# Start-up phase of the shifted-matmul kernel rebuilt on TensorE: history handling, first-iteration sums, weight differences, PSUM pool layout and the final store

A Trainium2 kernel in Tile, reviewed for correctness before it was run.

## The reference

~~~python
import numpy as np
def setup_inputs():
    B, S, D, K = 8, 4096, 512, 8
    return {
        "x": np.random.randn(B, S, D).astype(np.float32),
        "kernel": np.random.randn(K, D, D).astype(np.float32),
    }
def reference(x, kernel):
    B, S, D = x.shape
    K = kernel.shape[0]
    out = np.zeros_like(x)
    for k in range(K):
        if k == 0:
            shifted = x
        else:
            shifted = np.concatenate([np.zeros((B, k, D), dtype=np.float32), x[:, :-k, :]], axis=1)
        out += np.matmul(shifted, kernel[k])
    return out.astype(np.float32)
import numpy as _np_drawn
_drawn = setup_inputs
def setup_inputs():
    _np_drawn.random.seed(254267279)
    return _drawn()
~~~

## The kernel before

This version passed the check below.

~~~python
from contextlib import ExitStack
import concourse.bass as bass
import concourse.tile as tile
from concourse import bass_utils, mybir
from concourse._compat import with_exitstack
from concourse.masks import make_identity
LO, HI, MID = 0, 1, 2
@with_exitstack
def kernel_body(
    ctx: ExitStack,
    tc: tile.TileContext,
    x: bass.AP,
    kernel: bass.AP,
    out: bass.AP,
):
    nc = tc.nc
    B, S, D = x.shape
    K = kernel.shape[0]
    P = 128
    DC = D // P
    RUN = B * S // P
    G = S // RUN
    NIT = RUN // K
    assert K == 8 and D == 512 and S % RUN == 0 and RUN % K == 0
    bf = mybir.dt.bfloat16
    f32 = mybir.dt.float32
    ADD = mybir.AluOpType.add
    SUB = mybir.AluOpType.subtract
    MUL = mybir.AluOpType.mult
    PSUM = bass.MemoryType.PSUM
    xr = x.rearrange("b (g t) d -> (b g) t d", t=RUN)
    orr = out.rearrange("b (g t) d -> (b g) t d", t=RUN)
    kr = kernel.rearrange("k (c p) d -> p c k d", p=P)
    wpool = ctx.enter_context(tc.tile_pool(name="w", bufs=1))
    spool = ctx.enter_context(tc.tile_pool(name="s", bufs=1))
    xpool = ctx.enter_context(tc.tile_pool(name="x", bufs=2))
    ctx.enter_context(tc.manual_schedule())
    ident = spool.tile([P, P], bf, name="ident")
    make_identity(nc, ident)
    zero = spool.tile([P, D], bf, name="zero")
    nc.vector.memset(zero, 0.0)
    W = {}
    for a in (LO, HI, MID):
        for b_ in (LO, HI, MID):
            for c_ in (LO, HI, MID):
                W[a, b_, c_] = wpool.tile([P, DC, D], bf, name=f"w{a}{b_}{c_}")
    XT = spool.tile([P, K, D], bf, name="XT")
    D4 = spool.tile([P, K, D], bf, name="D4")
    D42 = spool.tile([P, K, D], bf, name="D42")
    D421 = spool.tile([P, K, D], bf, name="D421")
    D41 = spool.tile([P, 4, D], bf, name="D41")
    D2 = spool.tile([P, 5, D], bf, name="D2")
    D21 = spool.tile([P, 4, D], bf, name="D21")
    D1 = spool.tile([P, 2, D], bf, name="D1")
    F2 = spool.tile([P, 5, D], bf, name="F2")
    F21 = spool.tile([P, 4, D], bf, name="F21")
    F1 = spool.tile([P, 2, D], bf, name="F1")
    F0 = spool.tile([P, D], bf, name="F0")
    def tt(o, a, b, op):
        nc.vector.tensor_tensor(out=o, in0=a, in1=b, op=op)
    def load_x(i, h):
        xin = xpool.tile([P, 4, D], bf, name="xin")
        nc.gpsimd.dma_start(out=xin, in_=xr[:, K * i + 4 * h:K * i + 4 * h + 4, :])
        return xin
    def transpose_x(xin, h):
        nc.sync.dma_start_transpose(
            out=XT[:, 4 * h:4 * h + 4, :].rearrange("p j (c m) -> p (j c) m", m=P),
            in_=xin.rearrange("p j d -> p (j d)"))
    def pairs(z):
        return z.rearrange("p (a b) d -> p a (b d)", b=2)
    def prep_m():
        tt(D1[:, 0:2], XT[:, 7::-7], XT[:, 0:2], ADD)
        tt(pairs(D2[:, 1:5]), pairs(XT)[:, 3::-3], pairs(XT)[:, 0:2], ADD)
    def prep_d27():
        tt(D2[:, 0], XT[:, 5], XT[:, 7], ADD)
    def prep_d21():
        tt(D21[:, 0:4], D2[:, 0:4], D2[:, 1:5], ADD)
    def prep_d4(h):
        a, b = (XT[:, 4:8], XT[:, 0:4]) if h == LO else (XT[:, 0:4], XT[:, 4:8])
        tt(D4[:, 4 * h:4 * h + 4], a, b, ADD)
    def prep_d41(h):
        if h == LO:
            tt(D41[:, 0:2], D4[:, 7::-7], D4[:, 0:2], ADD)
        else:
            tt(D41[:, 2:4], D4[:, 3:5], D4[:, 4:6], ADD)
    def prep_d42(h):
        if h == LO:
            tt(pairs(D42)[:, 0:2], pairs(D4)[:, 3::-3], pairs(D4)[:, 0:2], ADD)
        else:
            tt(D42[:, 4:8], D4[:, 2:6], D4[:, 4:8], ADD)
    def prep_d421(h):
        if h == LO:
            tt(D421[:, 0:4:2], D42[:, 7:0:-6], D42[:, 0:4:2], ADD)
            tt(D421[:, 1:4:2], D42[:, 0:4:2], D42[:, 1:4:2], ADD)
        else:
            tt(D421[:, 4:8], D42[:, 3:7], D42[:, 4:8], ADD)
    nc.vector.memset(D421, 0.0)
    xi = [load_x(0, 0)]
    for b in range(B):
        nc.gpsimd.dma_start(out=D421[b * G + 1:(b + 1) * G, 1:8],
                            in_=xr[b * G:(b + 1) * G - 1, RUN - 7:RUN, :])
    def load_w(tap):
        n = K - 1 - tap
        nc.gpsimd.dma_start(out=W[n >> 2, n >> 1 & 1, n & 1], in_=kr[:, :, tap, :])
    def mid_a(b_, c_):
        tt(W[MID, b_, c_], W[HI, b_, c_], W[LO, b_, c_], SUB)
    def mid_b(a, c_):
        tt(W[a, MID, c_], W[a, HI, c_], W[a, LO, c_], SUB)
    def mid_c(a, b_):
        tt(W[a, b_, MID], W[a, b_, LO], W[a, b_, HI], SUB)
    for tap in (6, 4, 7, 5):
        load_w(tap)
    xi.append(load_x(0, 1))
    for tap in (2, 0, 3, 1):
        load_w(tap)
    with tc.tile_pool(name="t", bufs=1, space=PSUM) as tpool:
        H = tpool.tile([P, K, D], bf, name="hist")
        T = tpool.tile([P, K, D], bf, name="xt0")
        def transpose_pe(o, src, ts_):
            for t in ts_:
                for c in range(DC):
                    nc.tensor.transpose(o[:, t, c * P:(c + 1) * P],
                                        src[:, t % src.shape[1], c * P:(c + 1) * P], ident)
        transpose_pe(T, xi[0], range(0, 4))
        transpose_pe(H, D421, range(0, 8))
        nc.scalar.copy(out=XT[:, 0:4], in_=T[:, 0:4])
        nc.scalar.copy(out=F0, in_=T[:, 0])
        hs = D421[:, 4:8]
        nc.scalar.copy(out=hs, in_=H[:, 4:8])
        tt(D4[:, 5:8], H[:, 1:4], hs[:, 1:4], ADD)
        tt(D4[:, 0:4], hs, XT[:, 0:4], ADD)
        prep_d41(LO)
        mid_b(LO, HI)
        tt(D42[:, 7], D4[:, 5], D4[:, 7], ADD)
        prep_d42(LO)
        mid_c(LO, LO)
        prep_d421(LO)
        mid_b(LO, LO)
        mid_c(LO, MID)
        mid_c(LO, HI)
        transpose_pe(T, xi[1], range(4, 8))
        nc.scalar.copy(out=XT[:, 4:8], in_=T[:, 4:8])
        tt(F1[:, 0], hs[:, 3], XT[:, 0], ADD)
        tt(F1[:, 1], XT[:, 0], XT[:, 1], ADD)
        tt(F2[:, 0], hs[:, 1], hs[:, 3], ADD)
        tt(F2[:, 1:3], hs[:, 2:4], XT[:, 0:2], ADD)
        tt(F2[:, 3:5], XT[:, 0:2], XT[:, 2:4], ADD)
        tt(F21, F2[:, 0:4], F2[:, 1:5], ADD)
        prep_d4(HI)
        prep_d41(HI)
        prep_d42(HI)
        prep_d421(HI)
        prep_d27()
    xi = [load_x(1, 0), load_x(1, 1)]
    ppool = ctx.enter_context(tc.tile_pool(name="p", bufs=3, space=PSUM))
    qpool = ctx.enter_context(tc.tile_pool(name="q", bufs=1, space=PSUM))
    for k in range(4):
        pw = ppool.tile([P, 2, D], f32, name="pp") if k else qpool.tile([P, 2, D], f32, name="qq")
        for h in range(2):
            nc.tensor.matmul(pw[:, h], lhsT=ident, rhs=zero, start=True, stop=True)
    mpool = ctx.enter_context(tc.tile_pool(name="m", bufs=2))
    cpool = ctx.enter_context(tc.tile_pool(name="c", bufs=2))
    ypool = ctx.enter_context(tc.tile_pool(name="y", bufs=4))
    def product(bank, comp, w, start):
        for c in range(DC):
            nc.tensor.matmul(bank, lhsT=comp[:, c * P:(c + 1) * P], rhs=w[:, c, :],
                             start=start and c == 0, stop=c == DC - 1,
                             skip_group_check=True)
    class Node:
        pass
    def streams(i, a):
        if a == MID and i == 0:
            return (F0, [F1[:, 0], F1[:, 1]], [F2[:, 1], F2[:, 3]],
                    [F21[:, j] for j in range(4)])
        if a == MID:
            return (XT[:, 0], [D1[:, 0], D1[:, 1]], [D2[:, 1], D2[:, 3]],
                    [D21[:, j] for j in range(4)])
        o = 4 * a
        return (D4[:, o], [D41[:, 2 * a], D41[:, 2 * a + 1]], [D42[:, o], D42[:, o + 2]],
                [D421[:, o + j] for j in range(4)])
    def node_a1(i, a):
        n = Node()
        n.i, n.a, n.s = i, a, streams(i, a)
        n.q = qpool.tile([P, 2, D], f32, name="qq")
        product(n.q[:, 1], n.s[1][1], W[a, MID, HI], True)
        nc.scalar.copy(out=n.q[:, 0], in_=n.q[:, 1])
        n.p = {}
        return n
    def node_a0u(n):
        product(n.q[:, 0], n.s[1][0], W[n.a, MID, LO], False)
        product(n.q[:, 1], n.s[0], W[n.a, MID, MID], False)
    def node_seed(n):
        for b_ in range(2):
            n.p[b_] = ppool.tile([P, 2, D], f32, name="pp")
            if b_ == LO:
                nc.scalar.copy(out=n.p[b_][:, 1], in_=n.q[:, 1])
            else:
                nc.scalar.mul(out=n.p[b_][:, 1], in_=n.q[:, 1], mul=-1.0)
        n.dts = cpool.tile([P, D], f32, name="dts")
        nc.scalar.copy(out=n.dts, in_=n.q[:, 0])
    def node_v(n, b_):
        p = n.p[b_]
        product(p[:, 1], n.s[2][b_], W[n.a, b_, MID], False)
        if b_ == LO:
            tt(p[:, 0], n.dts, p[:, 1], SUB)
        else:
            nc.vector.scalar_tensor_tensor(out=p[:, 0], in0=p[:, 1], scalar=-1.0,
                                           in1=n.dts, op0=MUL, op1=SUB)
    ms = {}
    def node_l(n, b_, j):
        product(n.p[b_][:, j], n.s[3][2 * b_ + j], W[n.a, b_, j], False)
    def store(i, a, b_, y):
        t0 = K * i + 4 * a + 2 * b_
        nc.sync.dma_start(out=orr[:, t0:t0 + 2, :], in_=y)
    first = {}
    def node_e(n, b_):
        p = n.p[b_]
        if n.i == 0 and n.a == MID:
            for a in (LO, HI):
                y = first[a, b_]
                tt(y, y, p, ADD if a == LO else SUB)
                store(0, a, b_, y)
        elif n.a == MID:
            ms[b_] = mpool.tile([P, 2, D], f32, name="ms")
            nc.scalar.copy(out=ms[b_], in_=p)
        else:
            y = ypool.tile([P, 2, D], f32, name="y")
            if n.i == 0:
                nc.scalar.copy(out=y, in_=p)
                first[n.a, b_] = y
            else:
                tt(y, p, ms[b_], ADD if n.a == LO else SUB)
                store(n.i, n.a, b_, y)
    order = [(0, LO), (0, HI), (0, MID)]
    order += [(i, a) for i in range(1, NIT) for a in (MID, LO, HI)]
    nodes = [node_a1(*order[0])]
    node_a0u(nodes[0])
    node_seed(nodes[0])
    node_v(nodes[0], 0)
    node_v(nodes[0], 1)
    for k, (i, a) in enumerate(order):
        cur = nodes[k]
        stage = k % 3
        more = i + 1 < NIT
        if stage == 0 and more:
            transpose_x(xi[0], 0)
        node_l(cur, 0, LO)
        node_l(cur, 0, HI)
        if k < 2:
            node_l(cur, 1, LO)
            node_l(cur, 1, HI)
            node_e(cur, 0)
            if k == 0:
                mid_b(HI, HI)
                mid_c(HI, LO)
                mid_b(HI, LO)
                mid_c(HI, MID)
                mid_c(HI, HI)
                nodes.append(node_a1(*order[1]))
            else:
                mid_a(LO, HI)
                mid_a(HI, HI)
                mid_b(MID, HI)
                mid_a(LO, LO)
                mid_a(HI, LO)
                mid_b(MID, LO)
                mid_c(MID, MID)
                mid_c(MID, LO)
                mid_c(MID, HI)
                nodes.append(node_a1(*order[2]))
            node_e(cur, 1)
        nxt = nodes[k + 1] if k + 1 < len(order) else None
        if nxt:
            node_a0u(nxt)
        if k >= 2:
            node_l(cur, 1, LO)
            node_e(cur, 0)
        if nxt:
            node_seed(nxt)
        if stage == 0:
            if i:
                prep_d421(LO)
                prep_d41(HI)
        elif stage == 1:
            if more:
                prep_m()
            if i:
                prep_d421(HI)
        elif more:
            prep_d41(LO)
            prep_d42(LO)
            prep_d21()
        if nxt:
            node_v(nxt, 0)
            node_v(nxt, 1)
        if stage == 0:
            if i:
                prep_d42(HI)
                prep_d27()
        elif more:
            prep_d4(LO if stage == 1 else HI)
        if k >= 2:
            node_l(cur, 1, HI)
        if 1 <= k and k + 2 < len(order):
            nodes.append(node_a1(*order[k + 2]))
        if k >= 2:
            node_e(cur, 1)
        if stage == 1 and more:
            transpose_x(xi[1], 1)
            if i + 2 < NIT:
                xi = [load_x(i + 2, 0), load_x(i + 2, 1)]
_INS = ['x', 'kernel']
_OUTS = [((8, 4096, 512), 'float32')]
def kernel(**inputs):
    import numpy as _np
    import concourse.bacc as _bacc
    import concourse.tile as _tile
    from concourse import mybir as _mybir
    from concourse.bass_utils import run_bass_kernel_spmd as _run
    nc = _bacc.Bacc("TRN2", target_bir_lowering=False, num_devices=1)
    arrays, args = {}, []
    for name in _INS:
        a = _np.ascontiguousarray(inputs[name])
        if a.dtype.kind in "iu":
            a = a.astype(_np.int64)
        arrays[f"in_{name}_dram"] = a
        args.append(nc.dram_tensor(f"in_{name}_dram", a.shape, _mybir.dt.from_np(a.dtype), kind="ExternalInput").ap())
    for i, (shape, dtype) in enumerate(_OUTS):
        dt = _mybir.dt.from_np(_np.dtype(dtype))
        args.append(nc.dram_tensor(f"out_{i}_dram", shape, dt, kind="ExternalOutput").ap())
    with _tile.TileContext(nc) as tc:
        kernel_body(tc, *args)
    r = _run(nc, [arrays], core_ids=[0])
    got = tuple(r.results[0][f"out_{i}_dram"] for i in range(len(_OUTS)))
    return got[0]
~~~

## The change

The change shortens the time before the main product stream begins. History rows come in with two wide DMAs instead of eight small ones. Batch-start rows are dropped by an identity matrix whose batch-start columns are zero, and the first iteration's shifted sums are built directly on TensorE by accumulating transposes in PSUM. Two weight differences also move to TensorE, through an identity and a negated identity. PSUM becomes four named bank pairs used for the whole kernel, with dummy matmuls that warm the array and restore the written-bits, and the very last store is split over two DMA queues.

~~~diff
--- before.py
+++ after.py
@@ -34,12 +34,8 @@
     wpool = ctx.enter_context(tc.tile_pool(name="w", bufs=1))
     spool = ctx.enter_context(tc.tile_pool(name="s", bufs=1))
     xpool = ctx.enter_context(tc.tile_pool(name="x", bufs=2))
     ctx.enter_context(tc.manual_schedule())
-    ident = spool.tile([P, P], bf, name="ident")
-    make_identity(nc, ident)
-    zero = spool.tile([P, D], bf, name="zero")
-    nc.vector.memset(zero, 0.0)
     W = {}
     for a in (LO, HI, MID):
         for b_ in (LO, HI, MID):
             for c_ in (LO, HI, MID):
@@ -51,9 +47,9 @@
     D41 = spool.tile([P, 4, D], bf, name="D41")
     D2 = spool.tile([P, 5, D], bf, name="D2")
     D21 = spool.tile([P, 4, D], bf, name="D21")
     D1 = spool.tile([P, 2, D], bf, name="D1")
-    F2 = spool.tile([P, 5, D], bf, name="F2")
+    F2 = spool.tile([P, 2, D], bf, name="F2")
     F21 = spool.tile([P, 4, D], bf, name="F21")
     F1 = spool.tile([P, 2, D], bf, name="F1")
     F0 = spool.tile([P, D], bf, name="F0")
     def tt(o, a, b, op):
@@ -93,72 +89,104 @@
             tt(D421[:, 0:4:2], D42[:, 7:0:-6], D42[:, 0:4:2], ADD)
             tt(D421[:, 1:4:2], D42[:, 0:4:2], D42[:, 1:4:2], ADD)
         else:
             tt(D421[:, 4:8], D42[:, 3:7], D42[:, 4:8], ADD)
-    nc.vector.memset(D421, 0.0)
-    xi = [load_x(0, 0)]
-    for b in range(B):
-        nc.gpsimd.dma_start(out=D421[b * G + 1:(b + 1) * G, 1:8],
-                            in_=xr[b * G:(b + 1) * G - 1, RUN - 7:RUN, :])
+    ppool = ctx.enter_context(tc.tile_pool(name="p", bufs=1, space=PSUM))
+    def pair(k):
+        return ppool.tile([P, 2, D], f32, name=f"pp{k}")
+    H = D421
+    nc.gpsimd.dma_start(out=H[1:P, 4:8], in_=xr[0:P - 1, RUN - 4:RUN, :])
+    x0 = [load_x(0, 0)]
+    nc.gpsimd.dma_start(out=H[1:P, 1:4], in_=xr[0:P - 1, RUN - 7:RUN - 4, :])
+    ident = spool.tile([P, P], bf, name="ident")
+    make_identity(nc, ident)
+    identh = spool.tile([P, P], bf, name="identh")
+    nc.gpsimd.tensor_copy(out=identh, in_=ident)
+    nc.gpsimd.memset(identh[:, 0:P:G], 0.0)
+    identn = spool.tile([P, P], bf, name="identn")
+    nc.gpsimd.tensor_scalar_mul(out=identn, in0=ident, scalar1=-1.0)
+    zero = spool.tile([P, D], bf, name="zero")
+    nc.vector.memset(zero, 0.0)
+    nc.vector.memset(H[0:1], 0.0)
     def load_w(tap):
         n = K - 1 - tap
         nc.gpsimd.dma_start(out=W[n >> 2, n >> 1 & 1, n & 1], in_=kr[:, :, tap, :])
     def mid_a(b_, c_):
-        tt(W[MID, b_, c_], W[HI, b_, c_], W[LO, b_, c_], SUB)
+        return W[MID, b_, c_], W[HI, b_, c_], W[LO, b_, c_]
     def mid_b(a, c_):
-        tt(W[a, MID, c_], W[a, HI, c_], W[a, LO, c_], SUB)
+        return W[a, MID, c_], W[a, HI, c_], W[a, LO, c_]
     def mid_c(a, b_):
-        tt(W[a, b_, MID], W[a, b_, LO], W[a, b_, HI], SUB)
+        return W[a, b_, MID], W[a, b_, LO], W[a, b_, HI]
+    def by_dve(o, u, v):
+        tt(o, u, v, SUB)
+    def by_pe(o, u, v, prs):
+        for h in range(2):
+            pw = pair(prs[h])
+            for k in range(2):
+                nc.tensor.matmul(pw[:, k], lhsT=ident, rhs=u[:, 2 * h + k], start=True, stop=False)
+                nc.tensor.matmul(pw[:, k], lhsT=identn, rhs=v[:, 2 * h + k], start=False, stop=True)
+            nc.scalar.copy(out=o[:, 2 * h:2 * h + 2], in_=pw)
     for tap in (6, 4, 7, 5):
         load_w(tap)
-    xi.append(load_x(0, 1))
+    x0.append(load_x(0, 1))
     for tap in (2, 0, 3, 1):
         load_w(tap)
-    with tc.tile_pool(name="t", bufs=1, space=PSUM) as tpool:
-        H = tpool.tile([P, K, D], bf, name="hist")
-        T = tpool.tile([P, K, D], bf, name="xt0")
-        def transpose_pe(o, src, ts_):
-            for t in ts_:
-                for c in range(DC):
-                    nc.tensor.transpose(o[:, t, c * P:(c + 1) * P],
-                                        src[:, t % src.shape[1], c * P:(c + 1) * P], ident)
-        transpose_pe(T, xi[0], range(0, 4))
-        transpose_pe(H, D421, range(0, 8))
-        nc.scalar.copy(out=XT[:, 0:4], in_=T[:, 0:4])
-        nc.scalar.copy(out=F0, in_=T[:, 0])
-        hs = D421[:, 4:8]
-        nc.scalar.copy(out=hs, in_=H[:, 4:8])
-        tt(D4[:, 5:8], H[:, 1:4], hs[:, 1:4], ADD)
-        tt(D4[:, 0:4], hs, XT[:, 0:4], ADD)
-        prep_d41(LO)
-        mid_b(LO, HI)
-        tt(D42[:, 7], D4[:, 5], D4[:, 7], ADD)
-        prep_d42(LO)
-        mid_c(LO, LO)
-        prep_d421(LO)
-        mid_b(LO, LO)
-        mid_c(LO, MID)
-        mid_c(LO, HI)
-        transpose_pe(T, xi[1], range(4, 8))
-        nc.scalar.copy(out=XT[:, 4:8], in_=T[:, 4:8])
-        tt(F1[:, 0], hs[:, 3], XT[:, 0], ADD)
-        tt(F1[:, 1], XT[:, 0], XT[:, 1], ADD)
-        tt(F2[:, 0], hs[:, 1], hs[:, 3], ADD)
-        tt(F2[:, 1:3], hs[:, 2:4], XT[:, 0:2], ADD)
-        tt(F2[:, 3:5], XT[:, 0:2], XT[:, 2:4], ADD)
-        tt(F21, F2[:, 0:4], F2[:, 1:5], ADD)
-        prep_d4(HI)
-        prep_d41(HI)
-        prep_d42(HI)
-        prep_d421(HI)
-        prep_d27()
-    xi = [load_x(1, 0), load_x(1, 1)]
-    ppool = ctx.enter_context(tc.tile_pool(name="p", bufs=3, space=PSUM))
-    qpool = ctx.enter_context(tc.tile_pool(name="q", bufs=1, space=PSUM))
-    for k in range(4):
-        pw = ppool.tile([P, 2, D], f32, name="pp") if k else qpool.tile([P, 2, D], f32, name="qq")
+    def fill(pw):
         for h in range(2):
             nc.tensor.matmul(pw[:, h], lhsT=ident, rhs=zero, start=True, stop=True)
+    def transpose_pe(src, k):
+        o = pair(k).bitcast(bf).rearrange("p a (b d) -> p (a b) d", b=2)
+        for t in range(4):
+            for c in range(DC):
+                nc.tensor.transpose(o[:, t, c * P:(c + 1) * P], src[:, t, c * P:(c + 1) * P], ident)
+        return o
+    def x_at(t):
+        return (x0[0][:, t], ident) if t >= 0 else (H[:, 8 + t], identh)
+    def sums_pe(k, *sums):
+        pw = pair(k)
+        for h, ts_ in enumerate(sums):
+            for c in range(DC):
+                for n, t in enumerate(ts_):
+                    src, idt = x_at(t)
+                    nc.tensor.matmul(pw[:, h, c * P:(c + 1) * P], lhsT=src[:, c * P:(c + 1) * P],
+                                     rhs=idt, start=n == 0, stop=n == len(ts_) - 1,
+                                     skip_group_check=True)
+        return pw
+    for r in range(2):
+        for k in range(4):
+            fill(pair(k))
+    o = transpose_pe(x0[0], 0)
+    nc.scalar.copy(out=XT[:, 0:4], in_=o)
+    pw = sums_pe(1, (-4, 0), (-3, 1))
+    nc.vector.tensor_copy(out=D4[:, 0:2], in_=pw)
+    pw = sums_pe(2, (-2, 2), (-1, 3))
+    nc.vector.tensor_copy(out=D4[:, 2:4], in_=pw)
+    pw = sums_pe(3, (-5, -1))
+    nc.vector.tensor_copy(out=D4[:, 7], in_=pw[:, 0])
+    pw = sums_pe(0, (-7, -3), (-6, -2))
+    nc.scalar.copy(out=D4[:, 5:7], in_=pw)
+    prep_d41(LO)
+    pw = sums_pe(1, (-1, 0), (0, 1))
+    nc.scalar.copy(out=F1, in_=pw)
+    fill(pair(3))
+    tt(D42[:, 7], D4[:, 5], D4[:, 7], ADD)
+    prep_d42(LO)
+    pw = sums_pe(2, (-2, 0), (0, 2))
+    nc.scalar.copy(out=F2, in_=pw)
+    pw = sums_pe(0, (-3, -2, -1, 0), (-2, -1, 0, 1))
+    nc.scalar.copy(out=F21[:, 0:2], in_=pw)
+    by_dve(*mid_b(LO, HI))
+    pw = sums_pe(1, (-1, 0, 1, 2), (0, 1, 2, 3))
+    nc.scalar.copy(out=F21[:, 2:4], in_=pw)
+    nc.scalar.copy(out=F0, in_=XT[:, 0])
+    fill(pair(0))
+    fill(pair(1))
+    prep_d421(LO)
+    by_dve(*mid_c(LO, LO))
+    by_dve(*mid_b(LO, LO))
+    by_dve(*mid_c(LO, MID))
+    by_dve(*mid_c(LO, HI))
+    xi = [load_x(1, 0)]
     mpool = ctx.enter_context(tc.tile_pool(name="m", bufs=2))
     cpool = ctx.enter_context(tc.tile_pool(name="c", bufs=2))
     ypool = ctx.enter_context(tc.tile_pool(name="y", bufs=4))
     def product(bank, comp, w, start):
@@ -169,20 +197,22 @@
     class Node:
         pass
     def streams(i, a):
         if a == MID and i == 0:
-            return (F0, [F1[:, 0], F1[:, 1]], [F2[:, 1], F2[:, 3]],
+            return (F0, [F1[:, 0], F1[:, 1]], [F2[:, 0], F2[:, 1]],
                     [F21[:, j] for j in range(4)])
         if a == MID:
             return (XT[:, 0], [D1[:, 0], D1[:, 1]], [D2[:, 1], D2[:, 3]],
                     [D21[:, j] for j in range(4)])
         o = 4 * a
         return (D4[:, o], [D41[:, 2 * a], D41[:, 2 * a + 1]], [D42[:, o], D42[:, o + 2]],
                 [D421[:, o + j] for j in range(4)])
-    def node_a1(i, a):
+    def node_a1(k):
         n = Node()
-        n.i, n.a, n.s = i, a, streams(i, a)
-        n.q = qpool.tile([P, 2, D], f32, name="qq")
+        n.k, (n.i, n.a) = k, order[k]
+        a = n.a
+        n.s = streams(n.i, a)
+        n.q = pair(3)
         product(n.q[:, 1], n.s[1][1], W[a, MID, HI], True)
         nc.scalar.copy(out=n.q[:, 0], in_=n.q[:, 1])
         n.p = {}
         return n
@@ -190,9 +220,9 @@
         product(n.q[:, 0], n.s[1][0], W[n.a, MID, LO], False)
         product(n.q[:, 1], n.s[0], W[n.a, MID, MID], False)
     def node_seed(n):
         for b_ in range(2):
-            n.p[b_] = ppool.tile([P, 2, D], f32, name="pp")
+            n.p[b_] = pair((2 * n.k + b_) % 3)
             if b_ == LO:
                 nc.scalar.copy(out=n.p[b_][:, 1], in_=n.q[:, 1])
             else:
                 nc.scalar.mul(out=n.p[b_][:, 1], in_=n.q[:, 1], mul=-1.0)
@@ -224,21 +254,32 @@
             ms[b_] = mpool.tile([P, 2, D], f32, name="ms")
             nc.scalar.copy(out=ms[b_], in_=p)
         else:
             y = ypool.tile([P, 2, D], f32, name="y")
-            if n.i == 0:
+            if b_ == HI and n.k == len(order) - 1:
+                for j, eng in enumerate((nc.scalar, nc.sync)):
+                    tt(y[:, j], p[:, j], ms[b_][:, j], ADD if n.a == LO else SUB)
+                    eng.dma_start(out=orr[:, K * n.i + 4 * n.a + 2 * b_ + j, :], in_=y[:, j])
+            elif n.i == 0:
                 nc.scalar.copy(out=y, in_=p)
                 first[n.a, b_] = y
             else:
                 tt(y, p, ms[b_], ADD if n.a == LO else SUB)
                 store(n.i, n.a, b_, y)
     order = [(0, LO), (0, HI), (0, MID)]
     order += [(i, a) for i in range(1, NIT) for a in (MID, LO, HI)]
-    nodes = [node_a1(*order[0])]
+    nodes = [node_a1(0)]
     node_a0u(nodes[0])
     node_seed(nodes[0])
+    o = transpose_pe(x0[1], 2)
     node_v(nodes[0], 0)
     node_v(nodes[0], 1)
+    nc.scalar.copy(out=XT[:, 4:8], in_=o)
+    xi.append(load_x(1, 1))
+    prep_d4(HI)
+    prep_d41(HI)
+    by_dve(*mid_b(HI, HI))
+    prep_d42(HI)
     for k, (i, a) in enumerate(order):
         cur = nodes[k]
         stage = k % 3
         more = i + 1 < NIT
@@ -250,26 +291,29 @@
             node_l(cur, 1, LO)
             node_l(cur, 1, HI)
             node_e(cur, 0)
             if k == 0:
-                mid_b(HI, HI)
-                mid_c(HI, LO)
-                mid_b(HI, LO)
-                mid_c(HI, MID)
-                mid_c(HI, HI)
-                nodes.append(node_a1(*order[1]))
+                by_pe(*mid_a(LO, HI), (2, 0))
+                node_e(cur, 1)
+                fill(pair(2))
+                nodes.append(node_a1(1))
+                by_pe(*mid_a(HI, HI), (1, 0))
+                prep_d421(HI)
+                by_dve(*mid_b(HI, LO))
+                by_dve(*mid_c(HI, MID))
+                by_dve(*mid_c(HI, LO))
+                by_dve(*mid_c(HI, HI))
+                by_dve(*mid_b(MID, HI))
+                by_dve(*mid_a(LO, LO))
+                prep_d27()
             else:
-                mid_a(LO, HI)
-                mid_a(HI, HI)
-                mid_b(MID, HI)
-                mid_a(LO, LO)
-                mid_a(HI, LO)
-                mid_b(MID, LO)
-                mid_c(MID, MID)
-                mid_c(MID, LO)
-                mid_c(MID, HI)
-                nodes.append(node_a1(*order[2]))
-            node_e(cur, 1)
+                by_dve(*mid_a(HI, LO))
+                by_dve(*mid_b(MID, LO))
+                by_dve(*mid_c(MID, MID))
+                by_dve(*mid_c(MID, LO))
+                by_dve(*mid_c(MID, HI))
+                nodes.append(node_a1(2))
+                node_e(cur, 1)
         nxt = nodes[k + 1] if k + 1 < len(order) else None
         if nxt:
             node_a0u(nxt)
         if k >= 2:
@@ -300,10 +344,10 @@
         elif more:
             prep_d4(LO if stage == 1 else HI)
         if k >= 2:
             node_l(cur, 1, HI)
-        if 1 <= k and k + 2 < len(order):
-            nodes.append(node_a1(*order[k + 2]))
+        if k and k + 2 < len(order):
+            nodes.append(node_a1(k + 2))
         if k >= 2:
             node_e(cur, 1)
         if stage == 1 and more:
             transpose_x(xi[1], 1)
~~~

## The check

The check is the build for the chip, then a run in the instruction-level simulator with its race detector on. The run must end, and the outputs must be finite and agree with the reference within bounds. The ways it can end:

A. it passes
B. a data race: two accesses to the same memory (SBUF, PSUM or DRAM) that nothing orders, a PSUM bank conflict among them
C. a semaphore race: a wait that different increments can meet, or an increment or clear that is not ordered with a wait and can change what the wait sees
D. deadlock or hang: instructions wait on each other for ever, whether the build finds the cycle, the simulator stops, or the run times out
E. NaN or inf turns up in an output or on the way
F. wrong values: finite, but they differ from the reference by more than the check allows
G. a read of memory that was never written or still holds another tile's data, or an access out of bounds
H. the build refuses the kernel: no space, an operand or instruction that the hardware rules do not allow, or a check of the builder such as low-precision accumulation
I. the chip stops the program with an error

## The review, before the run

**PSUM written-bits (highest risk).** Seeds written by ScalarE or VectorE are accumulated onto by `product(..., False)`. As the Trainium skill's PSUM page states, such a matmul overwrites where the bit is clear, so every bank must have all bits set when seeded.
- `sums_pe` ends each bank with only the last 128 columns set. `transpose_pe` leaves the bits clear.
- Pair 3: `sums_pe(3, (-5, -1))`, then `fill(pair(3))`, then node 0's `n.q`. Safe.
- Pairs 0 and 1: the F21 sums, then `fill(pair(0))` and `fill(pair(1))`, then node 0's seeds. Safe.
- Pair 2: F2 sums, transpose of `x0[1]`, `by_pe` (full 512 columns per bank), `fill(pair(2))`, then node 1's `p[0]`. Safe.
- Pairs 0 and 1 after `by_pe`: both banks end fully set before node 1's `p[1]` and node 2's `p[0]`.
- From then on, `start=True` occurs only on `q[:, 1]`, whose first matmul writes all 512 columns.

**Accumulation inside `sums_pe`.** The `n` loop is innermost, so each column group finishes before the next `start` clears the bank's bits. The data stays.

**Slots and deadlock.** Four tags of 4 KiB with `bufs=1` take exactly 8 banks.
- Node k uses pairs 2k%3 and (2k+1)%3. Node k+1's `p[1]` reuses node k's `p[0]`, and `node_e(cur, 0)` precedes `node_seed(nxt)`.
- Node k+1's `p[0]` reuses node k-1's `p[1]`, evacuated one trip earlier.
- At k=0, `by_pe(..., (2, 0))` follows both the copy of `o` and `node_e(cur, 0)`. `by_pe(..., (1, 0))` follows `node_e(cur, 1)`.
- Each `n.q` is last read in `node_seed`, before the next `node_a1`. No wait points forward in program order.
- `ypool` holds four `first` tiles with `bufs=4`, as before.
- `xin` has two slots. `load_x(1, 0)` follows the last sums on `x0[0]`, and `load_x(1, 1)` follows `transpose_pe(x0[1], 2)`. No load that PE still needs sits behind them on the gpsimd queue.

**Uninitialised reads.** Slots 1..7 of `H` are written on partitions 1..127 by the two DMAs and on partition 0 by `memset(H[0:1])`. Slot 0 is unwritten on partitions 1..127, but `x_at` reaches only index 1 (t = -7). `D4[:, 4]` is unread until `prep_d4(HI)`. `prep_d421(LO)` fills slots 0..3 before use.

**History masking.** Partition p is 16b+g, so `identh[:, 0:P:G]` zeroes output columns 0, 16, ..., 112. The previous batch's rows there are finite and multiplied by zero.

**Indices.**
- D4[0..3] = x[j-4]+x[j]. D4[5..7] takes (-7,-3), (-6,-2), (-5,-1). All match the old sums.
- F1, the two F2 entries still used, and the four F21 entries match. `streams` now indexes `F2[:, 0]` and `F2[:, 1]`.
- Every weight difference is formed after its inputs and before its first product. `mid_b(MID, HI)` follows both `by_pe` calls.

**Overwrites.** `prep_d421(HI)` now runs at k=0, after the last PE read of `H` and before node 1's `node_l`. `prep_d27` reads XT[5] and XT[7] before `transpose_x(xi[1], 1)`. `prep_d4(HI)` and the `F0` copy precede the new XT[0:4].

**Numerics.** Identity products are exact in fp32, with one rounding to bf16. F21 loses a rounding step compared with before.

**Space and final store.** SBUF falls from about 204 to 202 KiB per partition. The last node writes rows 254 and 255 with matching [128, 512] shapes, subtracting for HI.

**Least trust.** `pair(k).bitcast(bf).rearrange("p a (b d) -> p (a b) d", b=2)` gives [128, 4, 512], two bf16 rows per bank. The arithmetic is right, but the view must be accepted and tracked as the same tile. The 127-partition casting DMA is unusual but stays within the sizes already used.

A 83%, B 4%, C 1%, D 2%, E 1%, F 3%, G 2%, H 4%, I 0%.
Forecast: A.

## The result

The version passed the check. It also gave the right result on a Trainium2 chip.

## Which parts matter

Each of these was run through the same check:

- the change without its part at lines 38 to 41 (from `ident = spool.tile([P, P], bf, name="ident")`) of the kernel before: passed the check

## Why

**Written-bits before each seed.** `product(..., False)` adds only where a bit is set, by the rule the review cites. The opening loop over `fill(pair(k))` is not enough, because later sums and transposes clear bits in every pair. In `sums_pe`, each column group's `start` clears its whole bank's bits, so only columns 384 to 511 of a used bank end set.

The repairs come after the last such use. `fill(pair(3))` follows `sums_pe(1, (-1, 0), (0, 1))`, long after pair 3's only sum. `fill(pair(0))` and `fill(pair(1))` follow the last F21 sums. Pair 2, after the F2 sums and the transpose of `x0[1]`, is next written by `by_pe`, whose first matmul per bank spans 512 columns, so the later `fill(pair(2))` is not needed for the bits.

Without `fill(pair(1))`, node 0's second seed would be overwritten in columns 0 to 383: finite, wrong values (not run).

**Loop order in `sums_pe`.** `for n, t in enumerate(ts_)` is innermost, so one column group ends before the next clears the bits. With `n` outside `c`, the second term would overwrite the first in three of four groups (not run).

**History rows.** Every partition enters the contraction, and zero times NaN is still NaN. `nc.vector.memset(H[0:1], 0.0)` is therefore needed even though column 0 of `identh` is zero. Slot 0 of the other partitions is still unwritten while the sums run, and t = -7 reaches only slot 1.

`H` is `D421` itself. `prep_d421(LO)` overwrites slots 1 to 3 after the D4 sums have read them. `prep_d421(HI)` overwrites slots 4 to 7 in trip k=0, after the F sums.

**Pair rotation.** Node k takes pairs 2k%3 and (2k+1)%3. In trip k=0, node 0 holds pairs 0 and 1. `node_e(cur, 0)` frees pair 0, then comes `by_pe(*mid_a(LO, HI), (2, 0))`, then `node_e(cur, 1)` frees pair 1, then `by_pe(*mid_a(HI, HI), (1, 0))`.

Suppose the first call named pair 1. Its matmul would stand earlier in code than the holder's release, the ScalarE copy in `node_e(cur, 1)`. The matmul would wait for that copy. The copy would stand behind `by_pe`'s own ScalarE copy, which waits for the matmul. With ScalarE kept in the order of the code, as `tc.manual_schedule()` suggests, that is a deadlock (not run).

**Weight differences and buffers.** `by_dve(*mid_b(MID, HI))` stands after both `by_pe` calls that make its inputs, and before `node_a1(2)`. `load_x(1, 0)` follows the last sum on `x0[0]`, and `load_x(1, 1)` follows the transpose of `x0[1]`, so two `xin` slots suffice.

**What the runs settle.** The full change passes. It also passes with the early `ident` and `zero` kept, so removing those four lines is not what keeps it correct. No run leaves out a fill, the memset, the masked identity or a reordered `by_pe`, so which of them the check would catch rests on the code.

## On a chip

A chip run is reported with the right result, so values on real PSUM are not left open for that run; its speed and its repeatability are not shown. The Trainium skill's PSUM page says bits and data persist between kernels on a core, and the code does not rest on what was left: before a bank's first seed, a `fill` or a `by_pe` in the same kernel has set the bits of all 512 of its columns.

## The review in hindsight

The forecast of A was right. The deciding step was following each pair to its last writer before the seed, above all "`sums_pe` ends each bank with only the last 128 columns set", and then finding the fill or `by_pe` that comes after it.

The second useful step was placing both `by_pe` calls after the copy of `o` and the `node_e` calls that free their pairs. That ruled out a deadlock over these pairs in trip k=0.

The overwrite paragraph is thin. It covers `prep_d421(HI)`, but does not say that `prep_d421(LO)` also destroys history slots 1 to 3. The code closes that point, since the sums with t from -7 to -5 stand earlier.

The memset of partition 0 is listed as filling unwritten bytes, without the reason it matters: the masked identity cannot remove a NaN.

The place named as least trusted, the `bitcast` and `rearrange` of a PSUM pair, was accepted by the build and gave right values.

## What to carry to other kernels

When PSUM banks are shared between start-up work and seeded accumulation, follow each bank to its last bit-clearing TensorE write before the seed (a matmul with `start=True`, or a transpose of 1- or 2-byte elements) and count which columns' bits are set from that write on; a fill before that write does not count for the quadrants it covers. When a mask is applied by multiplying with zeros, check that everything masked has been written with finite values. When explicit bank tags replace a rotating pool, write out which tile holds each tag and check that its last access stands earlier in code than the next taker.
